# A change to a kernel

A Trainium2 kernel in raw Bass. Each change is traced through the code before it is run; then its result is given, and at the end why.

## The inputs

From the reference program:

~~~python
D_MODEL = 1024
BATCH = 1
SEQ = 256
DEPTH = 2
CTX_LEN = 256
GRID_W = 64
EPS = 1e-6
ROPE_BASE = 10000.0
Q_BLOCK = 128
MLA_HEADS = 4
MLA_Q_RANK = 256
MLA_KV_RANK = 128
MLA_NOPE_DIM = 128
MLA_ROPE_DIM = 64
MLA_V_DIM = 128
GLA_HEADS = 4
GLA_DK = 64
GLA_DV = 128
GLA_GATE_RANK = 16
GLA_TAU = 16.0
GLA_CHUNK = 64
DIFF_HEADS = 8
DIFF_DIM = 64
FFN_DIM = 2816
N_EXPERTS = 8
TOP_K = 2
EXPERT_DIM = 3584
MOE_BLOCK = 128
N_EVEN = (DEPTH + 1) // 2
N_ODD = DEPTH // 2
IN_A_SIZES = (MLA_Q_RANK, MLA_KV_RANK, MLA_ROPE_DIM,
              GLA_HEADS * GLA_DK, GLA_HEADS * GLA_DK, GLA_HEADS * GLA_DV, GLA_HEADS * GLA_DV,
              GLA_GATE_RANK, GLA_GATE_RANK)
IN_A_DIM = sum(IN_A_SIZES)
MIX_A_DIM = MLA_HEADS * MLA_V_DIM + GLA_HEADS * GLA_DV
MIX_C_DIM = DIFF_HEADS * 2 * DIFF_DIM
kernel_name = 'hybrid_mla_gla_diffattn_moe_dit'
~~~

The reference program's inputs, by name, type and shape:

~~~text
x: float32 [1, 256, 1024]
c: float32 [1, 1024]
ctx: float32 [1, 256, 1024]
c_ctx: float32 [1024]
w_mod: float32 [2, 1024, 6144]
b_mod: float32 [2, 6144]
g_pre_mix: float32 [2, 1024]
g_post_mix: float32 [2, 1024]
g_pre_ffn: float32 [2, 1024]
g_post_ffn: float32 [2, 1024]
w_in_a: float32 [1, 1024, 2016]
mla_g_q: float32 [1, 256]
mla_w_uq: float32 [1, 256, 768]
mla_g_kv: float32 [1, 128]
mla_w_ukv: float32 [1, 128, 1024]
gla_w_gate_f: float32 [1, 16, 256]
gla_b_gate_f: float32 [1, 256]
gla_w_gate_b: float32 [1, 16, 256]
gla_b_gate_b: float32 [1, 256]
gla_g_out: float32 [1, 128]
w_out_a: float32 [1, 1024, 1024]
w_qkv_c: float32 [1, 1024, 3072]
diff_lq1: float32 [1, 64]
diff_lk1: float32 [1, 64]
diff_lq2: float32 [1, 64]
diff_lk2: float32 [1, 64]
diff_g_out: float32 [1, 128]
w_out_c: float32 [1, 1024, 1024]
ffn_w_gate: float32 [1, 1024, 2816]
ffn_w_up: float32 [1, 1024, 2816]
ffn_w_down: float32 [1, 2816, 1024]
moe_w_router: float32 [1, 1024, 8]
moe_w_gate: float32 [1, 8, 1024, 3584]
moe_w_up: float32 [1, 8, 1024, 3584]
moe_w_down: float32 [1, 8, 3584, 1024]
~~~

## The kernel

This version passes the check below. Parts that the changes do not touch are left out, as marked.

~~~python
import math
from contextlib import ExitStack
import numpy as np
import concourse.bass as bass
from concourse import mybir
D, T_CTX, T_LAT = 1024, 256, 256
T = T_CTX + T_LAT
KT = D // 128
TT = T // 128
EPS = 1e-6
MLA_H, Q_RANK, KV_RANK, NOPE, ROPE, VD = 4, 256, 128, 128, 64, 128
MLA_SCALE = (NOPE + ROPE) ** -0.5
# ... lines 13 to 25 left out
SLOTS, PIECE = 7, 2048
SPLITS = 3
BANKS = 8
QK_ORDER = (4, 5, 6, 7, 0, 1, 2, 3)
def columns(*widths):
    at, out = 0, {}
    for name, width in widths:
        out[name] = (at, at + width)
        at += width
    return out, at
CONST, CONST_W = columns(
    ("ident", 128), ("ones", 128), ("tri_f", 128), ("tri_b", 128), ("before", 128), ("rot", 128),
    ("cos", 256), ("sin", 256), ("masks", 12 * 128), ("diag2", 128), ("iota", 256), ("lower8", 64))
PARAM, PARAM_W = columns(
# ... lines 40 to 45 stand in the diff
    pieces, where, tiles, split = [], {}, [], []
    def split_linear(label, src, index, c0, c1, last):
        split.append(len(pieces))
        linear(label, src, index, KT, c0, c1, last)
    def linear(label, src, index, rows, c0, c1, last):
        kmax = PIECE // (c1 - c0)
        n = -(-rows // kmax)
        step = -(-rows // n)
        where[label] = []
        for k0 in range(0, rows, step):
            k1 = min(k0 + step, rows)
            where[label].append((len(pieces), k0, k1, c1 - c0))
            pieces.append((src, index, k0, k1, c0, c1, last))
    def mod(*chunks):
        for g in chunks:
            linear(("mod", g), "w_mod", g // 12, KT, g % 12 * 512, g % 12 * 512 + 512, ("mod", g))
            tiles.append(("mod", g))
            tiles.extend(("modT", x) for x in mod_rows(g))
# ... lines 64 to 80 left out
    linear("ukv", "mla_w_ukv", 0, 1, 0, 1024, ("v", 3))
    tiles.extend(("qn", h) for h in range(4))
    tiles.extend(("qr", p) for p in range(2))
    tiles.extend(("kn", h) for h in range(4))
    tiles.extend(("v", t) for t in range(TT))
    tiles.extend([("rotq", 0), ("rotq", 1), "rotk"])
    tiles.extend(("gx", t) for t in range(TT))
    mod(5)
    tiles.extend(x for x in mla_steps())
    tiles.extend(("cum", d, k) for d in range(2) for k in range(2))
    tiles.extend(("att", "diag", h) for h in range(4))
    for d in range(2):
        mod(6 + d)
# ... lines 94 to 112 stand in the diff
        tiles.extend([("g", 2 * n), ("g", 2 * n + 1), ("u", 2 * n), ("u", 2 * n + 1)])
# ... lines 114 to 124 stand in the diff
    for n in range(4):
        split_linear(("v1", n), "w_qkv_c", 0, 2048 + 256 * n, 2304 + 256 * n, ("v1", 3, n // 2))
    tiles.extend(("v1", t, n) for n in range(2) for t in range(TT))
# ... lines 128 to 143 stand in the diff
    return pieces, where, {name: i for i, name in enumerate(tiles)}, split
def pipelined(scores, probs, outs, units):
    steps = []
    for u in range(2):
        steps += scores(u)
    for u in range(units):
        if u + 2 < units:
            steps += scores(u + 2)
        if u % 2 == 0 and u:
            steps.append(outs(u // 2 - 1))
        steps.append(probs(u))
    steps.append(outs(units // 2 - 1))
    return steps
# ... lines 157 to 184 left out
    after = {}
    for c in range(EC):
        before = piece_of("d", c - 1) + 1 if c else piece_of("g", 1) + 1 if blocks == 1 else piece_of("u", 0) + 1
# ... lines 188 to 196 left out
def build(nc, stream, const_dram, param_dram, x_dram, out_dram):
# ... lines 198 to 202 left out
    with ctx:
        def sb(name, width, dt=f32):
            return ctx.enter_context(nc.sbuf_tensor(name, [128, width], dt))
# ... lines 206 to 299 left out
        def sem(name):
            if name not in made:
                made[name] = ctx.enter_context(nc.semaphore(name))
            return made[name]
# ... lines 304 to 324 left out
        def wait_piece(eng, n):
            eng.wait_ge(loaded[n % SLOTS], 16 * (n // SLOTS + 1))
# ... lines 327 to 352 left out
        block = ctx.enter_context(nc.Block())
        @block.sync
        def _(sp):
# ... lines 356 to 358 left out
                    wait_written(sp, pieces[n - SLOTS][6])
                if n == 2:
                    sp.dma_start(C[:], const_dram).then_inc(sem("const_loaded"), 16)
                w = (k1 - k0) * (c1 - c0)
                sp.dma_start(slot(n)[:, 0:w], stream[n, :, 0:w]).then_inc(loaded[n % SLOTS], 16)
            def expert_pieces(n, free):
                for s in range(SLOTS):
                    free(s)
                    q = (n_pre + s) % SLOTS
                    sp.dma_start(slot(q), stream[n + s]).then_inc(loaded[q], 16)
            expert_pieces(n_pre, lambda s: wait_written(sp, pieces[n_pre - SLOTS + s][6]))
            with sp.Fori(1, E * PER_EXPERT // SLOTS) as i:
                expert_pieces(n_pre + SLOTS * i, lambda s: sp.wait_ge(sem("piece_used"), SLOTS * i + (s - SLOTS + 1)))
# ... lines 372 to 378 stand in the diff
                if n >= BANKS:
                    pe.wait_ge(drained[n % BANKS], n // BANKS)
                return PS[:, n % BANKS, :]
            def done(ins, name):
                written_so_far[0] += 1
                assert tile_no[name] + 1 == written_so_far[0], name
                ins.then_inc(written, 1)
            written_so_far = [0]
            def mm(out, lhsT, rhs, start, stop):
                return nc.tensor.matmul(out, lhsT, rhs, start=start, stop=stop)
            def linear(name, label, cols, rhs, n, first, rows=KT, ready=None):
                b = claim(name)
                for kt in range(rows):
# ... lines 392 to 441 left out
            def mod(*chunks):
                for g in chunks:
                    b = claim(("mod", g))
                    for kt in range(KT):
                        wait_weight(pe, ("mod", g), kt)
                        i = mm(b[0:2, :], SC[:, kt, :], weight(("mod", g), kt), kt == 0, kt == KT - 1)
                    done(i, ("mod", g))
                    if g == 1:
                        pe.wait_ge(sem("const_loaded"), 16)
                    for x in mod_rows(g):
                        wait_drained(pe, ("mod", x))
                        b = claim(("modT", x))
                        for j in range(4):
                            i = nc.tensor.transpose(b[:, 2 * j:2 * j + 2], MROW[0:2, 128 * j:128 * j + 128],
                                                    IDENT[0:2, 0:2])
                        done(i, ("modT", x))
# ... lines 458 to 564 left out
                pairs(("att", "diag", h), gk, gq)
            for d in range(2):
                mod(6 + d)
                pe.wait_ge(sem("decayed_keys"), d + 1)
                for t in range(TT):
                    b = claim(("kT", d, t))
                    for k in range(2):
                        i = nc.tensor.transpose(b[:, 128 * k:128 * k + 128],
                                                AA[:, d, T * k + 128 * t:T * k + 128 * t + 128], IDENT)
                    done(i, ("kT", d, t))
            for d in range(2):
                for lv in range(6):
                    pe.wait_ge(sem("level_ready"), 6 * d + lv + 1)
# ... lines 578 to 583 stand in the diff
            for d in range(2):
                for p in range(2):
                    for r in range(2):
                        b = claim(("U", d, p, r))
                        for t in range(TT):
                            for hh in range(2):
                                i = mm(b[64 * hh:64 * hh + 64, 128 * t:128 * t + 128],
                                       KHT[64 * r:64 * r + 64, TT * d + t, 128 * p + 64 * hh:128 * p + 64 * hh + 64],
# ... lines 592 to 598 stand in the diff
            for h in range(GLA_H):
                p, r = h // 2, 64 * (h % 2)
                b = claim(("og", h))
                for d in range(2):
                    for r2 in range(2):
                        wait_drained(pe, ("U", d, p, r2))
                for t in range(TT):
                    mms = [(slice(128 * t, 128 * t + 128), GV[:, t, 128 * h:128 * h + 128],
                            ATT[:, h, 128 * t:128 * t + 128])]
                    for c in (2 * t, 2 * t + 1):
                        for d in range(2):
                            if has_state[d, c]:
                                mms.append((slice(64 * c, 64 * c + 64), state(d, p, c)[r:r + 64, :],
                                            QH[r:r + 64, 2 * d + p, 64 * c:64 * c + 64]))
                    for j, (cols, a, w) in enumerate(mms):
# ... lines 614 to 620 stand in the diff
            def y_ready(kt):
                if kt < 4:
                    wait_drained(pe, ("o", 2 * kt + 1))
                else:
                    pe.wait_ge(sem("gla_out"), kt - 3)
            quarters = [(128 * j, 128 * j + 128) for j in range(4)]
# ... lines 627 to 648 stand in the diff
            for n in range(2):
                split_token_major(2, [("v1", t, n) for t in range(TT)], [("v1", 2 * n), ("v1", 2 * n + 1)])
            for m in range(8):
                wait_drained(pe, ("qk", m))
                wait_drained(pe, ("qk", 8 + m))
                b = claim(("rot", m))
                mm(b[:, 0:256], ROT, Q1[:, m, :], True, True)
                done(mm(b[:, 256:512], ROT, K1[:, m, T_CTX:T], True, True), ("rot", m))
            for n in range(2):
                for t in range(TT):
                    wait_drained(pe, ("v1", t, n))
            for kind, u in diff_steps():
                if kind in ("s1", "s2"):
                    h, q = u // 2, u % 2
                    r = 0 if kind == "s1" else 64
                    pe.wait_ge(sem("diff_roped"), h + 1)
                    b = claim((kind, u))
# ... lines 666 to 672 stand in the diff
                        i = nc.tensor.transpose(b[:, 128 * k:128 * k + 128], E1[:, u % 3, 128 * k:128 * k + 128], IDENT)
                    done(i, ("dT", u))
                else:
                    wait_drained(pe, ("dT", 2 * u))
                    wait_drained(pe, ("dT", 2 * u + 1))
                    b = claim(("do", u))
# ... lines 679 to 685 stand in the diff
            linears(("out_c", 0), [(("yc", m), quarters[m]) for m in range(4)], hl, 256,
# ... lines 687 to 696 stand in the diff
                    if t == 0:
                        h_ready(3)(kt)
                    i = mm(b[:, 0:E], H[:, kt, T_CTX + 128 * t:T_CTX + 128 * t + 128],
                           param("router", 8 * kt, 8 * kt + 8), kt == 0, kt == KT - 1)
                done(i, ("lg", t))
            for t in range(2):
                for n in range(2):
                    b = claim(("ht", t, n))
                    for j in range(4):
                        i = nc.tensor.transpose(b[:, 128 * j:128 * j + 128],
                                                H[:, 4 * n + j, T_CTX + 128 * t:T_CTX + 128 * t + 128], IDENT)
                    done(i, ("ht", t, n))
            pe.wait_ge(sem("selected"), 1)
# ... lines 710 to 795 left out
            gather(0)
            with pe.Fori(0, E - 1) as e:
                flag = pe.value_load(FLAGS[0:1, bass.ds(e, 1)], min_val=0, max_val=1)
                with pe.If(flag > 0):
                    expert(e, 2)
                with pe.Else():
                    expert(e, 1)
            flag = pe.value_load(FLAGS[0:1, E - 1:E], min_val=0, max_val=1)
            with pe.If(flag > 0):
                expert(E - 1, 2, last=True)
            with pe.Else():
                expert(E - 1, 1, last=True)
            pe.wait_ge(sem("moe_squares"), 1)
# ... lines 809 to 815 stand in the diff
                count[name] = count.get(name, 0) + 1
                nc.scalar.activation(out, in_, func, **kw).then_inc(sem(name), 1)
# ... lines 818 to 824 stand in the diff
                    wait_written(act, ("mod", g))
                    if g:
                        wait_written(act, ("modT", g - 1))
                    drained_by(nc.scalar.activation(MROW[0:2, :], bank(("mod", g))[0:2, :], ACT.Copy), ("mod", g))
            def root(out, n):
                k = 5 + (D, Q_RANK, 2 * DIFF_D).index(n)
                nc.scalar.activation(out, out, ACT.Sqrt, bias=SMALL[:, k:k + 1]).then_inc(sem("rooted"), 1)
            def root_of(name, n, w):
                wait_written(act, name)
                root(bank(name)[:, 0:w], n)
            def squares(src, dst, lo, hi, ready=None):
                for j in range(4):
                    if ready is not None:
                        ready(j)
# ... lines 839 to 845 stand in the diff
                        act.wait_ge(sem("x_scaled"), 4 * stage + kt // 2 + 1)
                    for s in streams:
                        h = H[:, kt, 256 * s:256 * s + 256]
                        i = nc.scalar.activation(h, h, ACT.Identity, scale=COEF[:, 4 * layer + which, kt, s:s + 1],
                                                 bias=MOD[:, 48 * layer + 8 * seg + kt, s:s + 1])
                    i.then_inc(sem("h_ready"), 1)
                    if stage < 3 and kt:
                        input_high(stage, kt - 1)
                if stage < 3:
                    input_high(stage, KT - 1)
            def input_high(stage, kt):
                act.wait_ge(sem("h_ready"), KT * stage + kt + 1)
                nc.scalar.activation(HH[stage][:, kt, :], H[:, kt, :], ACT.Copy).then_inc(sem("h_hi"), 1)
            def split(k):
                wait_piece(act, split_pieces[k])
                wait_high_free(act, k)
                w = piece_width(k)
                nc.scalar.activation(high(k)[:, 0:w], slot(split_pieces[k])[:, 0:w],
                                     ACT.Copy).then_inc(sem("high_made"), 1)
# ... lines 865 to 873 stand in the diff
            modulate(0, 0, 0, (0, 1))
            split(1)
            split(2)
            mod(4)
            copy_out(("cq", 0), CQ[:, 0, :])
            copy_out(("cq", 1), CQ[:, 1, :])
            split(3)
            copy_out("ckv", CKV)
            wait_written(act, "kr")
            nc.scalar.activation(KR[0:64, :], bank("kr")[0:64, :], ACT.Copy)
            drained_by(nc.scalar.activation(KR[64:128, :], bank("kr")[0:64, :], ACT.Copy), "kr")
            split(4)
            for m, src in enumerate((CQ[:, 0, :], CQ[:, 1, :], CKV)):
# ... lines 887 to 906 left out
            def attend(steps):
                for kind, u in steps:
# ... lines 909 to 918 left out
                        g, q = u // 2, u % 2
                        if g >= 2:
                            wait_written(act, ("o", g - 2))
                        copy_out(("pT", u), PT[:, g % 2, 0:n, 128 * q:128 * q + 128],
                                 bank(("pT", u))[:, 0:128 * n].rearrange("p (k q) -> p k q", q=128))
                    elif kind in ("s1", "s2"):
                        j = kind == "s2"
                        act.wait_ge(sem("diff_max"), 2 * u + j + 1)
                        if u >= 3:
                            wait_written(act, ("dT", u - 3))
                        drained_by(nc.scalar.activation((E2 if j else E1)[:, u % 3, :], bank((kind, u)), ACT.Exp,
                                                        bias=STAT[:, 16 * j + u:16 * j + u + 1], scale=DIFF_SCALE,
                                                        accum_out=STAT[:, 32 + 16 * j + u:33 + 16 * j + u]), (kind, u))
# ... lines 932 to 938 stand in the diff
                                 bank(("dT", u)).rearrange("p (k q) -> p k q", q=128))
                    elif kind == "do":
                        wait_written(act, ("do", u))
                        nc.scalar.activation(SQD[:, u, :], bank(("do", u))[:, 0:256],
                                             ACT.Square).then_inc(sem("diff_squares"), 1)
            act.wait_ge(sem("gate_abs"), 1)
            act_do("act_gate", LE, LE, ACT.Exp)
            act.wait_ge(sem("gate_plus"), 1)
            act_do("act_gate", LE, LE, ACT.Ln)
            mod(5)
            attend(mla_steps())
            for d in range(2):
                for k in range(2):
# ... lines 952 to 955 left out
                nc.scalar.activation(QH[:, 2 * d:2 * d + 2, :], CUM[:, 2 * d:2 * d + 2, :],
                                     ACT.Exp).then_inc(sem("decay_exp"), 1)
                act.wait_ge(sem("key_exponents"), d + 1)
                nc.scalar.activation(EX[:, d, :], EX[:, d, :], ACT.Exp).then_inc(sem("key_exp"), 1)
                edge = 63 if d == 0 else 0
                nc.scalar.activation(STAT[:, 64 + 16 * d:80 + 16 * d].rearrange("p (k c) -> p k c", c=8),
                                     CUM[:, 2 * d:2 * d + 2, edge::CHUNK], ACT.Exp).then_inc(sem("chunk_decay"), 1)
            mod(6)
            for t in range(2 * TT):
                if t == TT:
                    mod(7)
                name = ("kT", t // TT, t % TT)
                copy_out(name, KHT[:, t, :], bank(name)[:, 0:256])
# ... lines 969 to 980 stand in the diff
                copy_out(("ya", m), YO[:, m, :])
# ... lines 982 to 1000 stand in the diff
                    drained_by(nc.scalar.activation(FF[:, m, :], bank(("g", m)), ACT.Silu), ("g", m))
                for k in (2 * n + 3, 2 * n + 4):
                    if k < FT:
                        split(k0 + k)
            for m in range(8):
                copy_out(("yf", m), YO[:, m, :])
# ... lines 1007 to 1025 stand in the diff
                        copy_out(("qk", m), Q1[:, m, :], bank(("qk", m))[:, 0:256])
                    else:
                        copy_out(("qk", m), K1[:, m - 8, :])
# ... lines 1029 to 1035 stand in the diff
                copy_out(("yc", m), YO1[:, m, :], bank(("yc", m))[:, 0:256])
# ... lines 1037 to 1048 stand in the diff
            act.wait_ge(sem("gate_logits"), 1)
            act_do("gate_exp", RT[:, 40:42], RT[:, 40:42], ACT.Exp)
            def expert_high(e, q):
                n = n_pre + q
                act.wait_ge(loaded[n % SLOTS], 16 * (PER_EXPERT // SLOTS * e + (n // SLOTS + 1)))
                if q >= SPLITS:
                    act.wait_ge(sem("piece_used"), PER_EXPERT * e + (q - SPLITS + 1))
                nc.scalar.activation(HI[:, q % SPLITS * PIECE:(q % SPLITS + 1) * PIECE], slot(n),
                                     ACT.Copy).then_inc(sem("hi_made"), 1)
            def tokens_high(n, e):
                act.wait_ge(sem(f"gathered_{n}"), e + 1)
                nc.scalar.activation(XH[:, 1024 * n:1024 * n + 1024], banks(2 * n, 2),
                                     ACT.Copy).then_inc(sem(f"x_hi_{n}"), 1)
            def expert(e, blocks, last=False):
# ... lines 1063 to 1091 left out
            for q in range(2):
                expert_high(0, q)
            tokens_high(0, 0)
            with act.Fori(0, E - 1) as e:
                flag = act.value_load(FLAGS[0:1, bass.ds(e, 1)], min_val=0, max_val=1)
                with act.If(flag > 0):
                    expert(e, 2)
                with act.Else():
                    expert(e, 1)
            flag = act.value_load(FLAGS[0:1, E - 1:E], min_val=0, max_val=1)
            with act.If(flag > 0):
                expert(E - 1, 2, last=True)
            with act.Else():
# ... lines 1105 to 1111 stand in the diff
            def do(ins, name="dve_step"):
                count[name] = count.get(name, 0) + 1
                ins.then_inc(sem(name), 1)
                dve.wait_ge(sem(name), count[name])
            def drain(ins, name):
                drained_by(ins, name)
                wait_drained(dve, name)
            def mod(*chunks):
                for g in chunks:
                    wait_written(dve, ("modT", g))
                    b = bank(("modT", g))[:, 0:8].rearrange("p (m s) -> p m s", s=2)
                    bias = param("b_mod", 4 * g, 4 * g + 4).unsqueeze(2)
                    drain(V_.tensor_tensor(MOD[:, 4 * g:4 * g + 4, :], b, bias.to_broadcast([128, 4, 2]), ALU.add),
                          ("modT", g))
            def coefs(layer, *which):
                for w in which:
                    seg, gain, one = ((1, "g_pre_mix", 1.0), (2, "g_post_mix", 0.0),
                                      (4, "g_pre_ffn", 1.0), (5, "g_post_ffn", 0.0))[w]
                    c = COEF[:, 4 * layer + w, :, :]
                    m = MOD[:, 48 * layer + 8 * seg:48 * layer + 8 * seg + 8, :]
                    g = param(gain, 8 * layer, 8 * layer + 8).unsqueeze(2).to_broadcast([128, 8, 2])
                    do(V_.tensor_scalar(c, m, one, math.sqrt(D), ALU.add, ALU.mult))
                    do(V_.tensor_tensor(c, c, g, ALU.mult), "coefs" if w == which[-1] else "dve_step")
# ... lines 1135 to 1160 left out
            def residual(i, y, layer, which, streams, ready="x_ready"):
# ... lines 1162 to 1167 left out
                for kt in range(KT):
                    for n, s in enumerate(streams):
                        x = X[:, kt, 256 * s:256 * s + 256]
                        ins = V_.scalar_tensor_tensor(x, y[:, kt, 256 * n:256 * n + 256],
                                                      COEF[:, 4 * layer + which, kt, s:s + 1], x, ALU.mult, ALU.add)
# ... lines 1173 to 1185 left out
            coefs(0, 0)
# ... lines 1187 to 1214 left out
            def attend(steps):
                for kind, u in steps:
# ... lines 1217 to 1231 left out
                    elif kind in ("s1", "s2"):
                        j = kind == "s2"
                        c = 16 * j + u
                        wait_written(dve, (kind, u))
                        do(V_.reduce_max(STAT[:, c:c + 1], bank((kind, u)), axis=AX.X))
                        do(V_.tensor_scalar(STAT[:, c:c + 1], STAT[:, c:c + 1], -DIFF_SCALE, None, ALU.mult), "diff_max")
                    elif kind == "dT":
                        wait_drained(dve, ("s1", u))
                        wait_drained(dve, ("s2", u))
                        do(V_.reciprocal(STAT[:, 32 + u:33 + u], STAT[:, 32 + u:33 + u]))
                        do(V_.reciprocal(STAT[:, 48 + u:49 + u], STAT[:, 48 + u:49 + u]))
                        do(V_.tensor_scalar(E2[:, u % 3, :], E2[:, u % 3, :], STAT[:, 48 + u:49 + u], SMALL[:, 10:11],
                                            ALU.mult, ALU.mult))
# ... lines 1245 to 1251 stand in the diff
            do(V_.scalar_tensor_tensor(LE, LX, -1.0, LX, ALU.mult, ALU.min), "gate_abs")
            dve.wait_ge(sem("act_gate"), 1)
            do(V_.tensor_scalar(LE, LE, 1.0, None, ALU.add), "gate_plus")
            dve.wait_ge(sem("act_gate"), 2)
            do(V_.scalar_tensor_tensor(LX, LX, 0.0, LE, ALU.min, ALU.subtract), "log_decays")
            mod(4)
            attend(vector_steps(mla_steps()))
            def cum_of(d, k):
                return CUM[:, 2 * d + k, :].rearrange("p (c i) -> p c i", i=CHUNK)
            for h in range(GLA_H):
                wait_written(dve, ("att", "diag", h))
                a = ATT[:, h, :].rearrange("p (c t) -> p c t", t=128)
                drained_by(V_.tensor_tensor(a, bank(("att", "diag", h)).rearrange("p (c t) -> p c t", t=128),
# ... lines 1265 to 1307 left out
                    drained_by(V_.copy_predicated(ATT[:, h, :].rearrange("p (c t) -> p c t", t=128),
                                                  mask.unsqueeze(1).to_broadcast([128, TT, 128]),
                                                  bank(name).rearrange("p (c t) -> p c t", t=128)), name)
                for h in range(GLA_H):
                    wait_drained(dve, ("att", (n // 6, n % 6), h))
            exponents(0)
            mod(5)
            exponents(1)
            mod(6)
            decayed(0)
            for n in range(12):
                if n + 1 < 12:
                    decayed(n + 1)
# ... lines 1321 to 1326 stand in the diff
                for p in range(2):
                    left = [c for c in chunk_order[d]][:-1]
                    lasts = {r: [c for c in left if c % 2 == r][-1] for r in range(2)}
                    for r in range(2):
                        wait_written(dve, ("U", d, p, r))
                    for j, c in enumerate(left):
                        nxt = chunk_order[d][j + 1]
                        name = ("U", d, p, c % 2)
                        u = bank(name)[:, 128 * (c // 2):128 * (c // 2) + 128]
                        if j == 0:
                            ins = V_.tensor_copy(state(d, p, nxt), u)
                        else:
                            k = 64 + 16 * d + 8 * p + c
                            ins = V_.scalar_tensor_tensor(state(d, p, nxt), state(d, p, c), STAT[:, k:k + 1], u,
                                                          ALU.mult, ALU.add)
                        if lasts[c % 2] == c:
# ... lines 1343 to 1354 stand in the diff
                do(V_.scalar_tensor_tensor(y, AA[:, h // 2, T * (h % 2):T * (h % 2) + T], SMALL[:, 3:4], RST[:],
                                           ALU.mult, ALU.mult))
                do(V_.tensor_tensor(y, y, GR[:, h, :], ALU.mult), "gla_out")
# ... lines 1358 to 1374 stand in the diff
                for m in (2 * n, 2 * n + 1):
                    wait_written(dve, ("u", m))
                    wait_drained(dve, ("g", m))
# ... lines 1378 to 1396 stand in the diff
            for n in range(2):
                for t in range(TT):
                    wait_written(dve, ("v1", t, n))
                    drained_by(V_.tensor_copy(V1[:, t, 512 * n:512 * n + 512], bank(("v1", t, n))), ("v1", t, n))
                if n == 0:
                    split(k0 + 11)
            for m in range(8):
                wait_written(dve, ("rot", m))
                s2 = const("sin").unsqueeze(1).to_broadcast([128, 2, 256])
                drain(V_.tensor_tensor(TMP[:].rearrange("p (a b) -> p a b", b=256),
                                       bank(("rot", m)).rearrange("p (a b) -> p a b", b=256), s2, ALU.mult), ("rot", m))
                for j, x in enumerate((Q1[:, m, :], K1[:, m, T_CTX:T])):
# ... lines 1409 to 1426 stand in the diff
            for t in range(2):
                wait_written(dve, ("lg", t))
                drain(V_.tensor_copy(LG[:, t, :], bank(("lg", t))[:, 0:E]), ("lg", t))
                do(V_.max(RT[:, 16 + 8 * t:24 + 8 * t], LG[:, t, :]))
                do(V_.tensor_tensor(RT[:, 40 + t:41 + t], RT[:, 17 + 8 * t:18 + 8 * t], RT[:, 16 + 8 * t:17 + 8 * t],
                                    ALU.subtract), ("dve_step", "gate_logits")[t])
            for t in range(2):
                other = LG[:, t, :].unsqueeze(1).to_broadcast([128, 8, 8])
                own = LG[:, t, :].unsqueeze(2).to_broadcast([128, 8, 8])
                do(V_.tensor_tensor(CMP, other, own, ALU.is_gt))
                do(V_.tensor_tensor(CMQ, other, own, ALU.is_equal))
                do(V_.tensor_tensor(CMQ, CMQ, const("lower8").rearrange("p (a b) -> p a b", b=8), ALU.mult))
                do(V_.tensor_tensor(CMP, CMP, CMQ, ALU.add))
# ... lines 1440 to 1529 left out
def constants():
# ... lines 1531 to 1555 left out
    for d in range(2):
        for m in LEVELS:
            lo, hi = i % (2 * m) < m, j % (2 * m) >= m
            up, dn = i % (2 * m) >= m, j % (2 * m) < m
            block = i // (2 * m) == j // (2 * m)
            masks.append(block & (lo & hi if d == 0 else up & dn))
# ... lines 1562 to 1610 left out
~~~

## The check

Each version is built for the chip and then run in the instruction-level simulator with its race detector on. The run must end, and the outputs must be finite and agree with the reference within bounds. A version can fail by a data race, a semaphore race, a deadlock, NaN or inf, wrong values, a read of memory that it has not written, or a refusal by the build. The simulator fills memory that was never written with NaN and refuses most reads of bytes that still belong to an earlier tile.

## Change 1, to the kernel above

~~~diff
--- before.py
+++ after.py
@@ -40,6 +40,7 @@
     ("c", 16), ("g_pre_mix", 16), ("g_post_mix", 16), ("g_pre_ffn", 16), ("g_post_ffn", 16),
     ("b_mod", 96), ("g_q", 2), ("g_kv", 1), ("g_gla", 1), ("g_diff", 1),
     ("lq1", 64), ("lk1", 64), ("lq2", 64), ("lk2", 64), ("router", 64), ("w_gate", 512), ("b_gate", 512))
+MOD_LEVELS = {1: 8, 3: 9, 5: 10, 7: 11, 9: 12}
 def mod_rows(g):
     return [x for x in (g - 1, g) if (x == g - 1 and g not in (0, 4)) or (x == g and g in (3, 23))]
 def plan():
@@ -94,19 +95,21 @@
         tiles.extend(("kT", d, t) for t in range(TT))
     for n in range(12):
         tiles.extend(("att", (n // 6, n % 6), h) for h in range(4))
+        if n in MOD_LEVELS:
+            mod(MOD_LEVELS[n])
     tiles.extend(("U", d, p, r) for d in range(2) for p in range(2) for r in range(2))
-    mod(8, 9)
+    mod(13)
     tiles.extend(("og", h) for h in range(4))
-    mod(10)
+    mod(14)
     tiles.extend(("ssg", h) for h in range(4))
     for n in range(2):
         linear(("out_a", n), "w_out_a", 0, KT, 512 * n, 512 * n + 512, ("ya", 4 * n + 3))
     tiles.extend(("ya", m) for m in range(8))
-    mod(11)
+    mod(15)
     tiles.append(("ss", 1))
-    mod(12, 13)
+    mod(16, 17)
     tiles.append(("ss", 2))
-    mod(14)
+    mod(18)
     for n in range(FT // 2):
         split_linear(("fg", n), "ffn_w_gate", 0, 256 * n, 256 * n + 256, ("g", 2 * n + 1))
         split_linear(("fu", n), "ffn_w_up", 0, 256 * n, 256 * n + 256, ("u", 2 * n + 1))
@@ -114,11 +117,11 @@
     for m in range(8):
         linear(("fd", m), "ffn_w_down", 0, FT, 128 * m, 128 * m + 128, ("yf", m))
         tiles.append(("yf", m))
-    mod(15)
+    mod(19)
     tiles.append(("ss", 3))
-    mod(16, 17)
+    mod(20)
     tiles.append(("ss", 4))
-    mod(18)
+    mod(21)
     for n in QK_ORDER:
         split_linear(("qk", n), "w_qkv_c", 0, 256 * n, 256 * n + 256, ("qk", 2 * n + 1))
         tiles.extend([("qk", 2 * n), ("qk", 2 * n + 1)])
@@ -128,16 +131,14 @@
     tiles.extend(("rot", m) for m in range(8))
     for x in diff_steps():
         if x == ("dT", 0):
-            mod(19)
+            mod(22)
         tiles.append(x)
-    mod(20, 21)
+    mod(23)
     for n in range(2):
         linear(("out_c", n), "w_out_c", 0, KT, 512 * n, 512 * n + 512, ("yc", 4 * n + 3))
     tiles.extend(("ssd", h) for h in range(8))
     tiles.extend(("yc", m) for m in range(8))
-    mod(22)
     tiles.extend([("ss", 5), ("ss", 6)])
-    mod(23)
     tiles.extend([("lg", 0), ("lg", 1)])
     tiles.extend(("ht", t, n) for t in range(2) for n in range(2))
     tiles.extend([("pos", 0), ("pos", 1), "cnt"])
@@ -372,7 +373,7 @@
             sp.wait_ge(sem("out_ready"), 8)
             sp.dma_start(out_dram.rearrange("(k p) t -> p k t", p=128), X[:, :, T_CTX:T]).then_inc(sem("out_stored"), 16)
             sp.wait_ge(sem("out_stored"), 16)
-        @block.tensor
+        block.tensor
         def _(pe):
             def claim(name):
                 n = tile_no[name]
@@ -578,6 +579,8 @@
                     for h in range(GLA_H):
                         a = AA[:, lv % 2, :]
                         pairs(("att", (d, lv), h), a, a)
+                    if 6 * d + lv in MOD_LEVELS:
+                        mod(MOD_LEVELS[6 * d + lv])
             for d in range(2):
                 for t in range(TT):
                     wait_drained(pe, ("kT", d, t))
@@ -592,7 +595,7 @@
                                        GV[64 * r:64 * r + 64, t, 128 * (2 * p + hh):128 * (2 * p + hh) + 128],
                                        True, True)
                         done(i, ("U", d, p, r))
-            mod(8, 9)
+            mod(13)
             for h in range(GLA_H):
                 wait_drained(pe, ("att", (1, 5), h))
             pe.wait_ge(sem("decayed_queries"), 2)
@@ -614,7 +617,7 @@
                         i = nc.tensor.matmul(b[:, cols], a, w, start=j == 0, stop=j == len(mms) - 1,
                                              skip_group_check=True)
                 done(i, ("og", h))
-            mod(10)
+            mod(14)
             for h in range(GLA_H):
                 sum_squares(("ssg", h), lambda k: EX[:, h // 2, T * (h % 2):T * (h % 2) + T], T, 1,
                             lambda k: pe.wait_ge(sem("gla_squares"), h + 1))
@@ -627,22 +630,22 @@
             linears(("out_a", 0), [(("ya", m), quarters[m]) for m in range(4)], hx, T, y_ready)
             for m in range(4, 8):
                 linear(("ya", m), ("out_a", 1), quarters[m % 4], hx, T, m == 4)
-            mod(11)
+            mod(15)
             norm_sum(1, lambda k: SQY[:, k, :], T)
-            mod(12, 13)
+            mod(16, 17)
             norm_sum(2, lambda k: SQY[:, k, :], T)
-            mod(14)
+            mod(18)
             for n in range(FT // 2):
                 for x in "gu":
                     split_linear(1, ("f" + x, n), [((x, 2 * n + j), pair[j]) for j in range(2)], first=(x, n) == ("g", 0))
             for m in range(8):
                 linear(("yf", m), ("fd", m), (0, 128), lambda k: FF[:, k, :], T, True, rows=FT,
                        ready=(lambda k: wait_drained(pe, ("u", k))) if m == 0 else None)
-            mod(15)
+            mod(19)
             norm_sum(3, lambda k: SQY[:, k, :], T)
-            mod(16, 17)
+            mod(20)
             norm_sum(4, lambda k: SQY[:, k, :], T)
-            mod(18)
+            mod(21)
             for n in QK_ORDER:
                 split_linear(2, ("qk", n), [(("qk", 2 * n + j), pair[j]) for j in range(2)], 0 if n >= 4 else T_CTX,
                              first=n == QK_ORDER[0])
@@ -666,7 +669,7 @@
                     done(mm(b, Q1[r:r + 64, h, 128 * q:128 * q + 128], K1[r:r + 64, h, :], True, True), (kind, u))
                 elif kind == "dT":
                     if u == 0:
-                        mod(19)
+                        mod(22)
                     pe.wait_ge(sem("diff_probs"), u + 1)
                     b = claim(("dT", u))
                     for k in range(TT):
@@ -679,7 +682,7 @@
                     for k in range(TT):
                         i = mm(b[:, 0:256], V1[:, k, 128 * u:128 * u + 128], PT1[:, u % 2, k, :], k == 0, k == 3)
                     done(i, ("do", u))
-            mod(20, 21)
+            mod(23)
             for h in range(DIFF_H):
                 sum_squares(("ssd", h), lambda k: SQD[:, h, :], 256, 1,
                             lambda k: pe.wait_ge(sem("diff_squares"), h + 1))
@@ -687,10 +690,8 @@
                     lambda k: pe.wait_ge(sem("diff_out"), k + 1))
             for m in range(4, 8):
                 linear(("yc", m), ("out_c", 1), quarters[m % 4], hl, 256, m == 4)
-            mod(22)
             norm_sum(5, lambda k: SQ1[:, k, :], 256)
             norm_sum(6, lambda k: SQ1[:, k, :], 256)
-            mod(23)
             for t in range(2):
                 b = claim(("lg", t))
                 for kt in range(KT):
@@ -809,7 +810,7 @@
             for kt in range(KT):
                 i = mm(PS[:, 0, 0:256], ONES, SQ7[:, kt, :], kt == 0, kt == KT - 1)
             i.then_inc(sem("moe_sum"), 1)
-        @block.scalar
+        block.scalar
         def _(act):
             count = {}
             def act_do(name, out, in_, func, **kw):
@@ -818,7 +819,7 @@
                 act.wait_ge(sem(name), count[name])
             act.wait_ge(sem("param_loaded"), 16)
             nc.scalar.activation(SC_[:], param("c"), ACT.Silu).then_inc(sem("silu_c"), 1)
-            wait_piece(act, 2)
+            wait_piece(act, 0)
             act.dma_start(X, x_dram.rearrange("(k p) t -> p k t", p=128)).then_inc(sem("x_loaded"), 16)
             def mod(*chunks):
                 for g in chunks:
@@ -839,7 +840,7 @@
                     nc.scalar.activation(dst[:, 2 * j:2 * j + 2, :], src[:, 2 * j:2 * j + 2, lo:hi],
                                          ACT.Square).then_inc(sem("squares"), 1)
             def modulate(layer, which, stage, streams):
-                act.wait_ge(sem("coefs"), {(0, 0): 1, (0, 2): 2, (1, 0): 4, (1, 2): 6}[layer, which])
+                act.wait_ge(sem("coefs"), {(0, 0): 1, (0, 2): 2, (1, 0): 3, (1, 2): 5}[layer, which])
                 seg = 0 if which == 0 else 3
                 for kt in range(KT):
                     if kt % 2 == 0:
@@ -865,9 +866,10 @@
             def copy_out(name, dst, src=None, func=ACT.Copy, **kw):
                 wait_written(act, name)
                 drained_by(nc.scalar.activation(dst, bank(name) if src is None else src, func, **kw), name)
+            mod(0, 1)
             act.wait_ge(sem("x_loaded"), 16)
             squares(X, SQ0, 0, T)
-            mod(0, 1, 2, 3)
+            mod(2, 3)
             act.wait_ge(sem("eps_ready"), 3)
             split(0)
             root_of(("ss", 0), D, T)
@@ -932,7 +934,7 @@
                     elif kind == "dT":
                         g, q = u // 2, u % 2
                         if u == 0:
-                            mod(19)
+                            mod(22)
                         if g >= 2:
                             wait_written(act, ("do", g - 2))
                         copy_out(("dT", u), PT1[:, g % 2, :, 128 * q:128 * q + 128],
@@ -969,12 +971,14 @@
             for n in range(12):
                 act.wait_ge(sem("level_exponents"), n + 1)
                 nc.scalar.activation(EX[:, n % 2, :], EX[:, n % 2, :], ACT.Exp).then_inc(sem("level_exp"), 1)
-            mod(8, 9)
+                if n - 2 in MOD_LEVELS:
+                    mod(MOD_LEVELS[n - 2])
+            mod(13)
             for h in range(GLA_H):
                 wait_written(act, ("og", h))
                 nc.scalar.activation(EX[:, h // 2, T * (h % 2):T * (h % 2) + T], bank(("og", h)),
                                      ACT.Square).then_inc(sem("gla_squares"), 1)
-            mod(10)
+            mod(14)
             for h in range(GLA_H):
                 root_of(("ssg", h), DV, T)
             for m in range(8):
@@ -982,19 +986,19 @@
             for m in range(8):
                 wait_drained(act, ("ya", m))
             squares(YO, SQY, 0, T)
-            mod(11)
+            mod(15)
             root_of(("ss", 1), D, T)
             def x_ready(base):
                 return lambda j: act.wait_ge(sem("x_ready"), base + 2 * j + 2)
             squares(X, SQY, 0, T, x_ready(0))
-            mod(12, 13)
+            mod(16, 17)
             k0 = STAGE_PIECES[1][0]
             split(k0)
             root_of(("ss", 2), D, T)
             modulate(0, 2, 1, (0, 1))
             split(k0 + 1)
             split(k0 + 2)
-            mod(14)
+            mod(18)
             for n in range(FT // 2):
                 for m in (2 * n, 2 * n + 1):
                     wait_written(act, ("g", m))
@@ -1007,19 +1011,19 @@
             for m in range(8):
                 wait_drained(act, ("yf", m))
             squares(YO, SQY, 0, T)
-            mod(15)
+            mod(19)
             act.wait_ge(sem("lam_logits"), 1)
             act_do("lam_exp", SMALL[:, 8:10], SMALL[:, 8:10], ACT.Exp)
             root_of(("ss", 3), D, T)
             k0 = STAGE_PIECES[2][0]
             split(k0)
             squares(X, SQY, 0, T, x_ready(8))
-            mod(16, 17)
+            mod(20)
             root_of(("ss", 4), D, T)
             modulate(1, 0, 2, (0, 1))
             split(k0 + 1)
             split(k0 + 2)
-            mod(18)
+            mod(21)
             for i, n in enumerate(QK_ORDER):
                 for m in (2 * n, 2 * n + 1):
                     if m < 8:
@@ -1029,7 +1033,7 @@
                 split(k0 + i + 3)
             split(k0 + 11)
             attend(diff_steps())
-            mod(20, 21)
+            mod(23)
             for h in range(DIFF_H):
                 root_of(("ssd", h), 2 * DIFF_D, 256)
             for m in range(8):
@@ -1037,12 +1041,10 @@
             for m in range(8):
                 wait_drained(act, ("yc", m))
             squares(YO1, SQ1, 0, 256)
-            mod(22)
             root_of(("ss", 5), D, 256)
             squares(X, SQ1, T_CTX, T, x_ready(16))
             root_of(("ss", 6), D, 256)
             modulate(1, 2, 3, (1,))
-            mod(23)
             for t in range(2):
                 for n in range(2):
                     copy_out(("ht", t, n), HTOK[:, t, 512 * n:512 * n + 512])
@@ -1105,7 +1107,7 @@
                 expert(E - 1, 1, last=True)
             act.wait_ge(sem("moe_sum"), 1)
             root(PS[:, 0, 0:256], D)
-        @block.vector
+        block.vector
         def _(dve):
             count = {}
             V_ = nc.vector
@@ -1245,7 +1247,7 @@
                         do(V_.scalar_tensor_tensor(E1[:, u % 3, :], E1[:, u % 3, :], STAT[:, 32 + u:33 + u],
                                                    E2[:, u % 3, :], ALU.mult, ALU.subtract), "diff_probs")
                         if u == 0:
-                            mod(18)
+                            mod(21)
                     elif kind == "do":
                         dve.wait_ge(sem("diff_squares"), u + 1)
                         drain(V_.tensor_copy(OD[:, u, :], bank(("do", u))[:, 0:256]), ("do", u))
@@ -1321,6 +1323,9 @@
                 if n + 2 < 12:
                     exponents(n + 2)
                 add_scores(n)
+                if n in MOD_LEVELS:
+                    mod(MOD_LEVELS[n] - 1)
+            coefs(0, 1, 2, 3)
             for d in range(2):
                 dve.wait_ge(sem("chunk_decay"), d + 1)
             for d in range(2):
@@ -1343,12 +1348,11 @@
                             drain(ins, name)
                         else:
                             do(ins, "states_step")
-            mod(7, 8)
+            mod(12)
             for h in range(GLA_H):
                 dve.wait_ge(sem("gla_squares"), h + 1)
                 drain(V_.tensor_copy(AA[:, h // 2, T * (h % 2):T * (h % 2) + T], bank(("og", h))), ("og", h))
-            mod(9)
-            coefs(0, 1, 2)
+            mod(13)
             for h in range(GLA_H):
                 rstd(("ssg", h), RST[:], DV, T)
                 y = H[:, 4 + h, :]
@@ -1358,17 +1362,18 @@
             def after_drained(names):
                 for x in names:
                     wait_drained(dve, x)
-            mod(10)
+            mod(14)
             after_drained([("ya", m) for m in range(8)])
             residual(1, YO, 0, 1, (0, 1))
-            mod(11, 12)
-            coefs(0, 3)
+            mod(15, 16)
+            coefs(1, 0)
             k0 = STAGE_PIECES[1][0]
             split(k0)
             scaled(2, X, 0, T, 1)
             split(k0 + 1)
             split(k0 + 2)
-            mod(13)
+            mod(17)
+            coefs(1, 1)
             for n in range(FT // 2):
                 if 2 * n + 3 < FT:
                     split(k0 + 2 * n + 3)
@@ -1378,19 +1383,17 @@
                     drain(V_.tensor_tensor(FF[:, m, :], FF[:, m, :], bank(("u", m)), ALU.mult), ("u", m))
                 if 2 * n + 4 < FT:
                     split(k0 + 2 * n + 4)
-            mod(14)
+            mod(18)
             after_drained([("yf", m) for m in range(8)])
             residual(3, YO, 0, 3, (0, 1))
             k0 = STAGE_PIECES[2][0]
-            mod(15, 16)
-            coefs(1, 0)
+            mod(19)
             split(k0)
             scaled(4, X, 0, T, 2)
             for k in range(1, 11):
                 split(k0 + k)
                 if k == 2:
-                    mod(17)
-                    coefs(1, 1)
+                    mod(20)
             dve.wait_ge(sem("lam_exp"), 1)
             do(V_.tensor_tensor(SMALL[:, 10:11], SMALL[:, 8:9], SMALL[:, 9:10], ALU.subtract))
             do(V_.tensor_scalar(SMALL[:, 10:11], SMALL[:, 10:11], LAM_INIT, None, ALU.add))
@@ -1409,18 +1412,15 @@
                     do(V_.tensor_tensor(x, x, const("cos"), ALU.mult))
                     do(V_.tensor_tensor(x, x, TMP[:, 256 * j:256 * j + 256], ALU.add), ("dve_step", "diff_roped")[j])
             attend(vector_steps(diff_steps()))
-            mod(19, 20)
+            mod(22, 23)
+            coefs(1, 2, 3)
             for h in range(DIFF_H):
                 rstd(("ssd", h), RST[:, 0:256], 2 * DIFF_D, 256)
                 do(V_.scalar_tensor_tensor(H[:, h, T_CTX:T], OD[:, h, :], SMALL[:, 4:5], RST[:, 0:256], ALU.mult,
                                            ALU.mult), "diff_out")
             after_drained([("yc", m) for m in range(8)])
-            mod(21)
-            coefs(1, 2)
             residual(5, YO1, 1, 1, (1,))
             scaled(6, X, T_CTX, T)
-            mod(22, 23)
-            coefs(1, 3)
             LG, RK, SEL = view(RT, 0, 2, E), view(RT, 48, 2, E), view(RT, 64, 2, E)
             GATE, SPOS, CMP = view(RT, 80, 2, E), view(RT, 96, 2, E), view(RT, 128, 8, 8)
             CMQ = view(RT, 192, 8, 8)
~~~

### Trace

1. The diff, hunk by hunk.
- `MOD_LEVELS` is a new table, levels 1, 3, 5, 7, 9 to modulation chunks 8 to 12.
- `plan()` moves the mod tiles and pieces: 8–12 go between the `att` levels, 13–23 move earlier. This renumbers `tile_no`, hence PSUM banks (`n % BANKS`) and weight slots.
- `@block.tensor` becomes `block.tensor`; the PE body has matching mod moves.
- `@block.scalar` becomes `block.scalar`; the ACT body has `wait_piece(act, 0)`, new `coefs` counts, an earlier `mod(0, 1)`, and mod moves.
- `@block.vector` becomes `block.vector`; the DVE body has mod and `coefs` moves.

2. Chunk lists: do all engines still cover each chunk once? PE: 8–12 in the level loop, then 13, 14, 15, 16, 17, 18, 19, 20, 21, 22, 23. The plan has the same order: 13 after `U`, 14 after `og`, 15 after `ya`, 16 and 17 after `ss 1`, 18 after `ss 2`, 19 after `yf`, 20, 21, 22 at `("dT", 0)`, 23. ACT lists the same. DVE handles modT rows one behind: `MOD_LEVELS[n] - 1` gives 7, 8, 9, 10, 11, then 12, 13, 14, 15, 16, 17, 18, 19, 20, 21, 22, 23. `mod_rows(23)` yields 22 and 23, so both exist. The lists agree.

3. `coefs` counts. The semaphore rises once per call, on the last `which`. Calls: `coefs(0, 0)` 1, `coefs(0, 1, 2, 3)` 2, `coefs(1, 0)` 3, `coefs(1, 1)` 4, `coefs(1, 2, 3)` 5. The dictionary `{(0, 0): 1, (0, 2): 2, (1, 0): 3, (1, 2): 5}` names exactly the calls that make those coefficients.

4. Are MOD rows written before `coefs` reads them? `coefs(0, 1, 2, 3)` reads up to segment 5, rows 40–47, chunks 10 and 11; DVE `mod(11)` ran at n = 9. `coefs(1, 0)` reads rows 56–63, chunks 14 and 15; `mod(14)` and `mod(15, 16)` precede. `coefs(1, 1)` reads rows 64–71, chunks 16 and 17; `mod(17)` precedes. `coefs(1, 2, 3)` reads rows 80–95, chunks 20–23; 20 is drained at k == 2, 21 inside `attend`, 22 and 23 just before. ACT's bias for layer 1 segment 0, chunks 12 and 13, is written before `coefs` reaches 3. All close.

5. Level loop ordering, taken as if the bodies run. PE after level 1 needs ACT to drain `("mod", 8)`; ACT does so at n = 3, after `level_exponents` 4, which comes from DVE `exponents(3)`, issued in DVE trip n = 1 before `add_scores(1)`. Middle: PE chunk 10 after level 5; ACT at n = 7 needs `exponents(7)`, issued in DVE trip 5 ahead of that trip's `mod(9)`. Last: chunk 12 after level 9; ACT at n = 11 needs `exponents(11)`, issued in DVE trip 9 before `mod(11)`. DVE `mod(11)` waits for modT 11, produced by PE's chunk 12 once ACT has drained it. No cycle in the printed lines; bodies of `exponents`, `decayed` and `add_scores` are left out.

6. ACT start: `wait_piece(act, 0)` waits on `loaded[0] >= 16`, incremented by sync's first weight load. ACT `mod(0, 1)` then needs PE's tiles, with `silu_c` made earlier, and `g == 1` needs `const_loaded`, incremented at n == 2. Nothing there depends on `x_loaded`, so the move itself is orderly.

7. Now the three registration lines. In the passing kernel `@block.tensor` hands the following function to the block, so its body is called and its instructions land on PE. After the change the line is the bare expression `block.tensor`, an attribute lookup whose result is dropped. `def _(pe):` then only binds the name `_`. Does anything call it later? The next lines are `block.scalar` with `def _(act):`, which rebinds `_`, then `block.vector` with `def _(dve):`. No printed line calls or registers any of them. The three bodies emit nothing, and the build-time assertion in `done` is never reached either.

8. What remains: `@block.sync` is untouched and its body is emitted. Trips n = 0 to 6 load slots 0–6 with no slot-reuse wait, and n == 2 also loads C; these complete. At n = 7 the loop executes `wait_written(sp, pieces[n - SLOTS][6])`, with piece 0 belonging to an early tile. That is a wait on `written` reaching at least 1. The only printed increment is `ins.then_inc(written, 1)` in PE's `done`, never issued. Sync stops there for ever.

9. Could another failure come first? Seven loads go to seven distinct slots, and the reuse of slot 0 is behind the wait, so no race appears. Constants go to a separate tensor C. No compute reads anything, so no unwritten read or NaN arises from these engines. The output DMA sits behind `sp.wait_ge(sem("out_ready"), 8)`, so wrong values cannot be stored. A Pool body, if any stands in the left-out lines, cannot stand in for matmul completions: only PE's `done` raises `written`. Unused builder functions are legal Python, so a refusal by the build is not shown by any line.

10. Is this a timing probe? The rest is a careful rescheduling of modulation work with consistent counts; the missing decorators look like damage to it rather than a stub.

11. Weighing: the rescheduling closes in steps 2 to 6. The lost registration in step 7 is certain on every schedule, and it is met at sync's eighth weight load. The forecast is a hang: the sync queue waits on `written` with no producer.

Verdict before the run: it deadlocks (chance of passing: 4 in 100).

### Result

The version deadlocked.

~~~text
DeadlockException: Deadlock detected!
simulate(): machine quiescent with 5 timeline(s) still parked — deadlock:
  The program has branches, so an instruction said to be still to come may never run.
  Core 0: SP is stuck at I-70 (DMACopy, kernel.py:364): tiles_written (Sem115) is 0 and must be >= 1. Nothing found on this core adds to it.
  Core 0: ACT is stuck at I-385 (EventSemaphore): barrier_Pool_Activation_PE_DVE_SP_release (Sem97) is 0 and must be >= 1. PL I-394 (EventSemaphore) would add 4, but comes 1 instruction after I-393, where PL is stuck.
  Core 0: PE is stuck at I-387 (EventSemaphore): barrier_Pool_Activation_PE_DVE_SP_release (Sem97) is 0 and must be >= 1. PL I-394 (EventSemaphore) would add 4, but comes 1 instruction after I-393, where PL is stuck.
  Core 0: DVE is stuck at I-389 (EventSemaphore): barrier_Pool_Activation_PE_DVE_SP_release (Sem97) is 0 and must be >= 1. PL I-394 (EventSemaphore) would add 4, but comes 1 instruction after I-393, where PL is stuck.
  Core 0: PL is stuck at I-393 (EventSemaphore): barrier_Pool_Activation_PE_DVE_SP_gather (Sem96) is 3 and must be >= 4. SP I-390 (Drain, just after kernel.py:374) would add 1, but comes 143 instructions after I-70, where SP is stuck.
~~~

## Trying a fix

Steps 7 and 8 found this fault: SP at I-70 needs `tiles_written` (Sem115) >= 1, has 0, and nothing found adds to it. ACT, PE and DVE stand only at barrier Sem97. All three bodies need their registering decorators back.

~~~diff
--- before.py
+++ after.py
@@ -374,5 +374,5 @@
             sp.dma_start(out_dram.rearrange("(k p) t -> p k t", p=128), X[:, :, T_CTX:T]).then_inc(sem("out_stored"), 16)
             sp.wait_ge(sem("out_stored"), 16)
-        block.tensor
+        @block.tensor
         def _(pe):
             def claim(name):
@@ -811,5 +811,5 @@
                 i = mm(PS[:, 0, 0:256], ONES, SQ7[:, kt, :], kt == 0, kt == KT - 1)
             i.then_inc(sem("moe_sum"), 1)
-        block.scalar
+        @block.scalar
         def _(act):
             count = {}
@@ -1108,5 +1108,5 @@
             act.wait_ge(sem("moe_sum"), 1)
             root(PS[:, 0, 0:256], D)
-        block.vector
+        @block.vector
         def _(dve):
             count = {}
~~~

With the decorators back, the bodies are emitted and PE's `done` raises `written`. The risk is a second fault in the rescheduling, which has not yet run. Its tile order agrees in the plan and PE, the `coefs` counts come to 1, 2, 3 and 5, and DVE issues `exponents(n + 2)` before it waits for a chunk of level n. Left-out lines on early tiles and piece slots leave a small doubt. Chance of passing: 93 in 100.

The patched version passed the check.

The run confirms that the three `@` signs suffice: the version ends with values within bounds, and the second fault that the forecast allowed for did not appear. It is a cure and gives up nothing, since every moved `mod` and `coefs` call stays; the patched version was not run on a chip. No hunk of the rescheduling was tested alone. The forecast's doubt about early tiles and piece slots rested on left-out lines.

## Why change 1 failed

The rule comes from the code: an engine's body is emitted only if its function is handed to the block, and a bare attribute lookup hands over nothing. Before the change the decorators did this, so every wait on `written` had PE's increments behind it.

A chip would hang too (not run): the Trainium skill's page "Debugging Trainium Hangs" names unsatisfiable semaphore waits as a usual cause of a kernel hang.

The trace in hindsight. The forecast was right. Step 7 decided it, and step 8 followed it to sync's eighth weight load; both hold. The chunk lists of step 2, the `coefs` counts of step 3 and the level-loop trips of step 5 recount correctly. Step 5 errs on one wait. It makes `("modT", 11)` wait until ACT has drained chunk 12, but `wait_drained(pe, ("mod", x))` with x = 11 waits for chunk 11. ACT drains chunk 11 at n = 9, behind `exponents(9)` of DVE trip 7. In the same way the transposes inside PE's `mod(8)` wait for chunk 7; the drain of chunk 8 is needed only later, for the reuse of its bank and for `("modT", 8)`. The slip does not touch the verdict, since the chunk really waited for is drained earlier. The failing run does not test the rescheduling, but the patched version keeps that whole rescheduling, so its pass settles the doubt for the simulator. Step 5 rested in part on the left-out bodies of `exponents`, `decayed` and `add_scores`, and said so. Step 9 left open whether a Pool body exists; the message shows Pool stuck only at the closing barrier.

To carry over. In a large rescheduling diff, read the lines that register each engine's body as well as the moved calls: a decorator turned into a bare attribute can build without complaint, and an engine whose body is still emitted can then wait on increments that no instruction makes.
